# A change to a kernel

A Trainium2 kernel in Tile for eight cores. Each change is traced through the code before it is run; then its result is given, and at the end why.

## The inputs

From the reference program:

~~~python
D_MODEL = 1024
BATCH = 1
SEQ = 2048
DEPTH = 2
N_MIXERS = 3
BLOCK = 128
NORM_EPS = 1e-6
SB_HEADS = 16
SB_HEAD_DIM = 64
SB_WIDTH = SB_HEADS * SB_HEAD_DIM
MLA_HEADS = 8
MLA_NOPE_DIM = 128
MLA_ROPE_DIM = 64
MLA_QK_DIM = MLA_NOPE_DIM + MLA_ROPE_DIM
MLA_V_DIM = 128
MLA_Q_RANK = 256
MLA_KV_RANK = 128
MLA_WIDTH = MLA_HEADS * MLA_V_DIM
ROPE_THETA = 10000.0
SWA_HEADS = 16
SWA_KV_HEADS = 4
SWA_GROUP = SWA_HEADS // SWA_KV_HEADS
SWA_HEAD_DIM = 64
SWA_WINDOW = 128
SWA_WIDTH = SWA_HEADS * SWA_HEAD_DIM
kernel_name = 'hybrid_sb_mla_swa_gated_trunk'
_drawn_inputs = setup_float32
def setup_float32(seed: int = 0) -> dict:
    key = jax.random.key(0)
    ks = jax.random.split(key, 24)
    sb_in = 4 * SB_WIDTH
    mla_in = MLA_Q_RANK + MLA_KV_RANK + MLA_ROPE_DIM + MLA_WIDTH
    swa_in = SWA_WIDTH + 2 * SWA_KV_HEADS * SWA_HEAD_DIM + SWA_WIDTH
    return {
        'x': jax.random.normal(ks[0], (BATCH, SEQ, D_MODEL), jnp.float32),
        'l0_norm': _gain(ks[1], D_MODEL),
        'l0_w_in': _dense(ks[2], D_MODEL, sb_in),
        'l0_w_out': _dense(ks[3], SB_WIDTH, D_MODEL),
        'l1_norm': _gain(ks[4], D_MODEL),
        'l1_w_in': _dense(ks[5], D_MODEL, mla_in),
        'l1_q_a_norm': _gain(ks[6], MLA_Q_RANK),
        'l1_w_uq': _dense(ks[7], MLA_Q_RANK, MLA_HEADS * MLA_QK_DIM),
        'l1_kv_a_norm': _gain(ks[8], MLA_KV_RANK),
        'l1_w_ukv': _dense(ks[9], MLA_KV_RANK, MLA_HEADS * (MLA_NOPE_DIM + MLA_V_DIM)),
        'l1_q_head_norm': _gain(ks[10], MLA_QK_DIM),
        'l1_k_head_norm': _gain(ks[11], MLA_QK_DIM),
        'l1_w_out': _dense(ks[12], MLA_WIDTH, D_MODEL),
        'l2_norm': _gain(ks[13], D_MODEL),
        'l2_w_in': _dense(ks[14], D_MODEL, swa_in),
        'l2_q_head_norm': _gain(ks[15], SWA_HEAD_DIM),
        'l2_k_head_norm': _gain(ks[16], SWA_HEAD_DIM),
        'l2_sinks': 0.5 * jax.random.normal(ks[17], (SWA_HEADS,), jnp.float32),
        'l2_w_out': _dense(ks[18], SWA_WIDTH, D_MODEL),
        'l3_norm': _gain(ks[19], D_MODEL),
        'l3_w_in': _dense(ks[20], D_MODEL, sb_in),
        'l3_w_out': _dense(ks[21], SB_WIDTH, D_MODEL),
    }
def setup_float32(seed=0):
    import zlib
    import numpy as np
    out = dict(_drawn_inputs(seed))
    spreads = {}
    factors = {'l0_norm': 4.636,
     'l1_norm': 8.0,
     'l1_q_a_norm': 8.0,
     'l1_kv_a_norm': 8.0,
     'l1_q_head_norm': 8.0,
     'l1_k_head_norm': 8.0}
    for name, (base, spread) in spreads.items():
        noise = np.random.default_rng([zlib.crc32(name.encode()), seed]).standard_normal(out[name].shape)
        drawn = base * np.exp(spread * noise) if base else spread * noise
        out[name] = __import__('jax').numpy.asarray(drawn.astype(out[name].dtype))
    for name, factor in factors.items():
        out[name] = (out[name] * factor).astype(out[name].dtype)
    return out
def setup_inputs():
    return {k: jnp.asarray(v).astype(jnp.bfloat16) for k, v in setup_float32(0).items()}
~~~

## The kernel

This version passes the check below. Parts that the changes do not touch are left out, as marked.

~~~python
import math
import numpy as np
import ml_dtypes
import concourse.bass as bass
from concourse import mybir
AF = mybir.ActivationFunctionType
OP = mybir.AluOpType
AX = mybir.AxisListType
BF = mybir.dt.bfloat16
F16 = mybir.dt.float16
F32 = mybir.dt.float32
I32 = mybir.dt.int32
GROUPS = [list(range(8))]
S = 2048
D = 1024
EPS = 1e-6
CORES = ("core_a", "core_b", "hbm")
def input_shard_spec():
    return {
        "l1_w_uq": (None, CORES),
        "l1_w_ukv": (None, CORES),
    }
class _Off:
    def __init__(self, t, lo):
        self.t, self.lo = t, lo
    def __getitem__(self, idx):
        a, b, c = idx
        return self.t[a, b, c.start - self.lo:c.stop - self.lo]
def _consts():
    ident = np.eye(128, dtype=np.float32)
# ... lines 31 to 36 left out
    fold = np.tile(np.eye(64, dtype=np.float32), (2, 2))
# ... lines 38 to 42 left out
    cs = np.concatenate([cos, cos, -sin, sin], axis=0).astype(np.float32)
# ... lines 44 to 50 left out
    def __init__(self):
        self.gens = []
    def add(self, *gens):
        self.gens.extend(gens)
    def step(self, n=1):
        while n and self.gens:
            try:
                next(self.gens[0])
                n -= 1
            except StopIteration:
                self.gens.pop(0)
    def drain(self):
        self.step(10 ** 9)
def take(g, n):
    for _ in range(n):
        next(g, None)
        yield
def _space(n):
    for _ in range(n):
        yield
def kernel(tc, ins, outs):
# ... lines 72 to 76 left out
    cs_dram = nc.inline_tensor(cs_np)
    csh_dram = nc.inline_tensor(cs_np.astype(np.float16))
    pid = nc.sync.partition_id()
    with tc.sbuf_pool(name="cst", bufs=1) as cst, \
# ... lines 81 to 88 left out
        warm = cst.tile([128, 2], F32, name="warm")
        nc.vector.memset(warm[:], 0.0)
        nc.scalar.activation(warm[:, 0:1], warm[:, 1:2], AF.Softplus)
        cb = cst.tile([128, 10 * 128], BF, name="cb")
        xn = [act.tile([128, D], BF, name=f"xn{a}") for a in range(2)]
# ... lines 94 to 98 left out
        g0 = cst.tile([128, 8], BF, name="g0")
        nc.sync.dma_start(g0[:], ins["l0_norm"][:].rearrange("(k p) -> p k", p=128))
        nc.sync.dma_start(cb[:, 128:1280], c_dram[:, 128:1280])
        ident, tri, ones, sel, fold = (cb[:, 0:128], cb[:, 128:256], cb[:, 384:512], cb[:, 512:640], cb[:, 640:768])
# ... lines 103 to 106 left out
        w0 = wp.tile([128, 8, 512], BF, name="w0", tag="w0")
        def load_w0(js):
            for j in js:
                nc.sync.dma_start(
                    out=w0[:, :, j * 128:(j + 1) * 128],
                    in_=ins["l0_w_in"][:, bass.ds(pid * 128 + j * 1024, 128)].rearrange("(k p) f -> p k f", p=128))
        load_w0((0,))
        identf = cst.tile([128, 128], F32, name="identf")
        rmask = cst.tile([128, 8, 16], BF, name="rmask")
        nc.gpsimd.memset(rmask[:], 1.0)
        nc.gpsimd.memset(rmask[:, :, 0:1], 0.0)
        c64 = cst.tile([128, 1], F16, name="c64")
        nc.vector.memset(c64[:], 0.5)
        onesf = cst.tile([128, 128], F32, name="onesf")
        nc.gpsimd.memset(onesf[:], 1.0)
        def rstd(dst, ssq, dim, shape, ps=slice(0, 128)):
            xs = wk.tile(shape, F32, name=f"nx{len(cnt)}", tag=f"nx{shape[1]}", bufs=1)
            t = wk.tile(shape, F32, name=f"nt{len(cnt)}", tag=f"nt{shape[1]}", bufs=1)
            cnt.append(0)
            g = 1.0 / 0.375 ** 2
            nc.vector.tensor_scalar(xs[ps], ssq, g / dim, g * EPS, OP.mult, OP.add)
            nc.vector.tensor_scalar(dst.bitcast(I32), xs[ps].bitcast(I32), -0.5, 1597463007.0, OP.mult, OP.add)
            nc.vector.tensor_tensor(t[ps], dst, dst, OP.mult)
            nc.vector.tensor_tensor(t[ps], t[ps], xs[ps], OP.mult)
            nc.vector.scalar_tensor_tensor(t[ps], t[ps], -10.0 / 3.0, t[ps], OP.add, OP.mult)
            nc.vector.scalar_tensor_tensor(dst, t[ps], 5.0, dst, OP.add, OP.mult)
        cnt = []
        xh = [lp.tile([128, 8, 128], F16, name=f"xh{a}", tag="L") for a in range(2)]
        x01 = wp.tile([128, 2, 8, 8, 64], F16, name="x01", tag="x01")
        x23 = wp.tile([128, 2, 8, 8, 64], F16, name="x23", tag="x23")
        xc = [x01[:, 0], x01[:, 1], x23[:, 0], x23[:, 1]]
        def gather_x(c):
            with tc.collective(replica_groups=GROUPS, shared_outs=[xc[c]], sems=1) as cc:
                (r,) = cc.sems
                inc = cc.remote_dma_broadcast_einops(xc[c], xh[c // 2][:, :, (c % 2) * 64:(c % 2) * 64 + 64], remote_sem=r, repeat="R p k t -> S p R k t")
                cc.wait_inc(r, inc, acquire=[xc[c]])
        s0 = wk.tile([128, 2], F32, name="s0", tag="s0", bufs=1)
        r0 = wk.tile([128, 2], F32, name="r0", tag="r0", bufs=1)
        segs = ((0, 0, 64), (0, 64, 128), (1, 0, 128))
        for a, b, e in segs:
            junk = lp.tile([128, D], BF, name=f"junk{a}{b}", tag="L")
            nc.scalar.activation(junk[b:e, :], xn[a][b:e, :], AF.Square, accum_out=s0[b:e, a:a + 1])
        DD = {}
        def seg_scale(a, b, e):
            ps = slice(b, e)
            r = r0 if (a, b) == (0, 0) else rb
            dh = wk.tile([128, 128], F16, name=f"dh{a}{b}", tag="dg", bufs=6)
            dl = wk.tile([128, 128], F16, name=f"dl{a}{b}", tag="dg", bufs=6)
            nc.vector.tensor_scalar(dh[ps, b:e], ident[ps, b:e], r[ps, a:a + 1], None, OP.mult)
            nc.vector.scalar_tensor_tensor(dl[ps, b:e], ident[ps, b:e], r[ps, a:a + 1], dh[ps, b:e], OP.mult, OP.subtract)
            DD[a, b] = dh, dl
        def seg_turn(a, b, e):
# ... lines 159 to 162 left out
            for q in range(2):
                pp = pm.tile([128, 4, n], F32, name=f"xt{a}{b}{q}", tag="mm")
# ... lines 165 to 180 left out
        rb = wk.tile([128, 2], F32, name="rb", tag="rb", bufs=1)
# ... lines 182 to 188 left out
        qT = act.tile([128, S], F16, name="qT")
        kT = act.tile([128, S], F16, name="kT")
        sg = act.tile([128, S], F16, name="sg")
        v = act.tile([128, 16, 128], F16, name="v")
        dv = act.tile([128, 20, 128], F16, name="dv")
        v0n = act.tile([128, 128], F16, name="v0n")
        v0b = act.tile([128, 128], F32, name="v0b")
        og = act.tile([128, S], F16, name="og")
        nc.vector.memset(v0n[:], 0.0)
        mode = ["B", 0]
        def ps_tile(shape, name):
            if mode[0] == "C":
                return po.tile(shape, F32, name=name, tag="o")
            if mode[0] == "A":
                mode[1] += 1
                if mode[1] % 3 == 0:
                    return po.tile(shape, F32, name=name, tag="o")
            return pm.tile(shape, F32, name=name, tag="mm")
# ... lines 207 to 227 left out
        def delta(c):
            if c == 0:
                nc.vector.tensor_scalar(v0n[0:1, :], v[0:1, 0, :], -1.0, None, OP.mult)
                pb = pm.tile([128, 128], F32, name="pb", tag="mm")
                nc.tensor.matmul(pb[:], ones, v0n[:], start=True, stop=True)
                nc.vector.tensor_copy(v0b[:], pb[:])
            lo = 4 * c - 1 if c else 0
            for part in range(2 if c else 1):
                if part:
                    pd = (pm if c == 2 else po).tile([128, 128], F32, name=f"pd{c}1", tag="mm" if c == 2 else "o")
                    blocks = [4 * c - 1]
                else:
                    pd = pm.tile([128, 4, 128], F32, name=f"pd{c}0", tag="mm")
                    blocks = range(4 * c, 4 * c + 4)
                for b in blocks:
                    dst = pd[:] if part else pd[:, b - 4 * c, :]
                    end = b == 4 * c + 3
                    nc.tensor.matmul(dst, dif, v[:, b, :], start=True, stop=end)
                    if not end:
                        nc.tensor.matmul(dst, nxt, v[:, b + 1, :], start=False, stop=True)
                if part:
                    nc.vector.tensor_copy(dv[:, c * 5 - 1, :], pd[:])
                else:
                    nc.vector.tensor_copy(dv[:, c * 5:c * 5 + 4, :], pd[:])
            yield
        L = {}
        W = {}
        A = {}
        TH = {}
        SL = {}
        T2 = {}
        OA = {}
        def phase_a(c):
            R = 4 * c + 4
            C = po.tile([128, 4, 2, 16], F32, name=f"C{c}", tag="o")
            nc.vector.memset(C[:], 0.0)
            def colsum(j):
                lt = L[c, j]
                for tb in range(max(0, j - 4 * c), 4):
                    for h in range(2):
                        nc.tensor.matmul(C[:, tb, h, R - 1 - j:R - j], lt[:, h, tb * 128:(tb + 1) * 128], ones[:, 0:1], start=True, stop=True)
            for j in range(4 * c + 3, -1, -1):
                lo = max(0, j - 4 * c) * 128
                ts = slice(c * 512 + lo, (c + 1) * 512)
                z = pz.tile([128, 2, 512], F32, name=f"za{c}_{j}", tag="z")
# ... lines 273 to 275 left out
                if lo and c == 0:
                    lt = lp.tile([128, 2, 512], F16, name=f"L{c}_{j}", tag="L")
                elif lo:
                    lt = _Off(lp.tile([128, 2, 512 - lo], F16, name=f"L{c}_{j}", tag=f"L{lo}", bufs=1), lo)
                else:
                    lt = lp.tile([128, 2, 512], F16, name=f"L{c}_{j}", tag="L")
                nc.scalar.activation(lt[:, :, lo:512], z[:, :, lo:512], AF.Softplus, scale=0.125)
                if j >= 4 * c:
                    blk = lt[:, :, lo:lo + 128]
                    (nc.vector if c >= 2 else nc.gpsimd).tensor_tensor(blk, blk, upper.unsqueeze(1).to_broadcast([128, 2, 128]), OP.mult)
                L[c, j] = lt
                if j + 2 <= 4 * c + 3:
# ... lines 288 to 291 left out
            cum = wk.tile([128, 128], F32, name=f"cum{c}", tag="cum", bufs=2)
# ... lines 293 to 296 left out
        def phase_b(c):
            R = 4 * c + 4
            w = wk.tile([128, 4, 2, 17], F32, name=f"w{c}", tag="w", bufs=2)
            acc = wk.tile([128, 4, 2, 64], F32, name=f"acc{c}", tag="acc", bufs=2)
            ah = wk.tile([128, 4, 128], F16, name=f"ah{c}", tag="ah", bufs=2)
            A[c] = ah
            pend = []
            def setup():
                wv = w[:].rearrange("p t h r -> p (t h) r")
                nc.gpsimd.memset(wv[:, :, 0:1], 1.0)
                nc.scalar.activation(wv[:, :, 1:R + 1], W[c][:].rearrange("p (a r) -> p a r", a=8)[:, :, 0:R], AF.Exp, scale=-1.0)
                nc.vector.tensor_tensor(acc[:], v0b[:].rearrange("p (h d) -> p h d", h=2).unsqueeze(1).to_broadcast([128, 4, 2, 64]),
                                        w[:, :, :, R:R + 1].to_broadcast([128, 4, 2, 64]), OP.mult)
                nc.gpsimd.tensor_tensor(acc[:], acc[:], v[:, 4 * c:4 * c + 4, :].rearrange("p t (h d) -> p t h d", h=2), OP.add)
            def av(j, at):
                i = j - 4 * c
                lo = max(0, i)
                o = po.tile([128, 4, 2, 64], F32, name=f"o{c}_{j}", tag="o")
                jc, ji = j // 4, j % 4
                slot = jc * 5 + (3 if i == 3 else 4 if ji == 3 else ji)
                for tb in range(lo, 4):
                    for h in range(2):
                        nc.tensor.matmul(o[:, tb, h, :], at[:, h, tb * 128:(tb + 1) * 128], dv[:, slot, h * 64:(h + 1) * 64],
                                         start=True, stop=True)
                tmp = wk.tile([128, 4, 2, 64], F16, name=f"tm{c}_{j}", tag="tmp", bufs=5)
                nc.vector.tensor_tensor(tmp[:, lo:4], o[:, lo:4], w[:, lo:4, :, R - 1 - j:R - j].to_broadcast([128, 4 - lo, 2, 64]),
                                        OP.mult)
                if c and j < 2:
                    T2.setdefault(c, []).append(tmp)
                    return
                dst = acc[:, lo:4] if j != (2 if c else 0) else ah[:].rearrange("p t (h d) -> p t h d", h=2)
                (nc.vector if c == 3 and j == 2 else nc.gpsimd).tensor_tensor(dst, acc[:, lo:4], tmp[:, lo:4], OP.add)
            for j in range(4 * c + 3, -1, -1):
                i = j - 4 * c
                lo = max(0, i) * 128
                z = pz.tile([128, 2, 512], F32, name=f"zb{c}_{j}", tag="z")
                lt = L.pop((c, j))
                for h in range(2):
                    nc.tensor.matmul(z[:, h, lo:512], tri, lt[:, h, lo:512], start=True, stop=True)
                at = wk.tile([128, 2, 512], F16, name=f"at{c}_{j}", tag="at", bufs=3)
                nc.scalar.activation(at[:, :, lo:512], z[:, :, lo:512], AF.Exp)
# ... lines 338 to 347 left out
            th = wk.tile([128, 512], F16, name=f"th{c}", tag="th")
# ... lines 349 to 352 left out
        def finish_b(c):
            cs = slice(c * 512, (c + 1) * 512)
            sl = wk.tile([128, 512], F16, name=f"sl{c}", tag="sl")
            SL[c] = sl
            nc.vector.scalar_tensor_tensor(sl[:], TH[c][:], 1.0, sg[:, cs], OP.add, OP.mult)
            yield
        def finish_c(c):
            cs = slice(c * 512, (c + 1) * 512)
            sl = SL[c]
            ah = A[c]
            ot = pm.tile([128, 4, 128], F32, name=f"ot{c}", tag="mm")
            for t in range(4):
                parts = [ah[:, t, :]] + [p[:, t].rearrange("p h d -> p (h d)") for p in T2.get(c, [])]
                for n, p in enumerate(parts):
                    nc.tensor.matmul(ot[:, t, :], p, ident, start=(n == 0), stop=(n == len(parts) - 1))
            nc.vector.scalar_tensor_tensor(og[:, cs], ot[:].rearrange("p t f -> p (t f)"), 0.5, sl[:], OP.mult, OP.mult)
            OA[c] = exchange(f"oa{c}", og[:, cs].rearrange("p (s f) -> p s f", s=8), rearrange="R p S f -> S p R f",
                             shape=[128, 8, 64], bufs=2)
            yield
        def exchange(name, src, dt=F16, rearrange=None, repeat=None, shape=None, dst=None, tag=None, bufs=1):
            if dst is None:
                dst = wp.tile(shape, dt, name=name, tag=tag or "x" + name[:2], bufs=bufs)[:]
            with tc.collective(replica_groups=GROUPS, shared_outs=[dst], sems=1) as cc:
                (r,) = cc.sems
                inc = cc.remote_dma_broadcast_einops(dst, src, remote_sem=r, rearrange=rearrange, repeat=repeat)
                cc.wait_inc(r, inc, acquire=[dst])
            return dst
        wq = wp.tile([128, 2, 256], BF, name="wq")
        wkv = wp.tile([128, 256], BF, name="wkv")
        w1 = wp.tile([128, 8, 1536], BF, name="w1", tag="w1")
        wo0 = wp.tile([128, 8, D], BF, name="wo0", tag="wo")
        csk = cst.tile([128, 4, 64], F32, name="csk")
        gqa = cst.tile([128, 2], BF, name="gqa")
        gkva = cst.tile([128, 1], BF, name="gkva")
        g1 = cst.tile([128, 8], BF, name="g1")
        gn = cst.tile([128, 1], F32, name="gn")
        K = {}
        def hold(dst, srct):
            nc.gpsimd.tensor_copy(dst, srct)
        def load_small():
            uq = ins["l1_w_uq"][:, :].rearrange("(k p) f -> p k f", p=128)
            nc.sync.dma_start(out=wq[:, :, 0:192], in_=uq)
            nc.sync.dma_start(out=wq[:, :, 192:224], in_=uq[:, :, 160:192])
            nc.sync.dma_start(out=wq[:, :, 224:256], in_=uq[:, :, 128:160])
            nc.sync.dma_start(out=wkv[:], in_=ins["l1_w_ukv"][:, :])
            nc.sync.dma_start(gqa[:], ins["l1_q_a_norm"][:].rearrange("(k p) -> p k", p=128))
            nc.sync.dma_start(gkva[:], ins["l1_kv_a_norm"][:].rearrange("(k p) -> p k", p=128))
            nc.sync.dma_start(g1[:], ins["l1_norm"][:].rearrange("(k p) -> p k", p=128))
            nc.sync.dma_start(identf[:], id_dram[:, :])
            for c in range(4):
                nc.sync.dma_start(csk[:, c, :], cs_dram[:, bass.ds(pid * 64 + c * 512, 64)])
            rope_parts = [(128, 192), (160, 192), (128, 160)]
            for name, src_name, parts in (("gqn", "l1_q_head_norm", [(0, 128)]), ("gkn", "l1_k_head_norm", [(0, 128)]),
                                          ("gqr", "l1_q_head_norm", rope_parts), ("gkr", "l1_k_head_norm", rope_parts)):
                t = cst.tile([128, 1], BF, name=name)
                p = 0
                for a, b in parts:
                    nc.sync.dma_start(t[p:p + b - a, :], ins[src_name][a:b].unsqueeze(1))
                    p += b - a
                K[name] = t
        def convert_small():
            for name in ("gqn", "gkn", "gqr", "gkr"):
                t32 = cst.tile([128, 1], F32, name=name + "f")
                nc.gpsimd.tensor_copy(t32[:], K[name][:])
                K[name] = t32
            nc.gpsimd.tensor_tensor(gn[:], K["gqn"][:], K["gkn"][:], OP.mult)
            nc.gpsimd.tensor_scalar(csk[:], csk[:], K["gkr"][:, 0:1], None, OP.mult)
            nc.gpsimd.tensor_tensor(gn[:], K["gqn"][:], K["gkn"][:], OP.mult)
        def load_wo(dst, name):
            for q in range(4):
                nc.sync.dma_start(out=dst[:, 2 * q:2 * q + 2, :],
                                  in_=ins[name][256 * q:256 * q + 256, :].rearrange("(k p) f -> p k f", p=128))
        def load_w1():
            wi = ins["l1_w_in"][:, :].rearrange("(k p) f -> p k f", p=128)
            nc.sync.dma_start(out=w1[:, :, 0:448], in_=wi[:, :, 0:448])
            nc.sync.dma_start(out=w1[:, :, 448:480], in_=wi[:, :, 416:448])
            nc.sync.dma_start(out=w1[:, :, 480:512], in_=wi[:, :, 384:416])
            for q in range(4):
                nc.sync.dma_start(out=w1[:, :, 512 + 256 * q:768 + 256 * q], in_=wi[:, :, 448 + 256 * q:704 + 256 * q])
        gm = og
        X = {}
        G = {}
        def late_tiles():
            nonlocal x1, vm, qn, qr, kn, kr
            t = wp.tile([128, 4096], F16, name="late", tag="w0")
            x1 = t[:, 0:2048].rearrange("p (c m t) -> p c m t", c=4, m=8)
            vm = t[:, 2048:4096].rearrange("p (b f) -> p b f", b=16)
            t = wp.tile([128, 4, 2048], F16, name="qk", tag="x23")
            qn, qr, kn, kr = (t[:, i] for i in range(4))
        x1 = vm = qn = qr = kn = kr = None
        def mla_in(c):
            oa = OA[c]
            a, e = c // 2, c % 2
            tail = c == 3
            sq = wk.tile([128, 8, 64], BF, name=f"sq1{c}", tag="sq1", bufs=1)
            x1g = wk.tile([128, 8, 64], F16, name=f"x1g{c}", tag="x1g", bufs=2)
            pp = ps_tile([128, 8, 64], f"op{c}")
            for m in range(8):
                nc.tensor.matmul(pp[:, m, :], xn[a][:, m * 128:(m + 1) * 128], ident[:, e * 64:e * 64 + 64], start=True, stop=False)
                for k in range(8):
                    nc.tensor.matmul(pp[:, m, :], wo0[:, k, m * 128:(m + 1) * 128], oa[:, k, :], start=False, stop=(k == 7))
                if m == 3:
                    yield
            nc.vector.tensor_tensor(x1g[:], pp[:], g1[:].unsqueeze(2).to_broadcast([128, 8, 64]), OP.mult)
            nc.scalar.activation(sq[:], pp[:], AF.Square)
            (nc.scalar.copy if c % 2 else nc.vector.tensor_copy)(x1[:, c], pp[:])
            yield
            r1 = wk.tile([128, 64], F32, name=f"r1{c}", tag="r1", bufs=2)
            pay = wk.tile([128, 5, 64], F16, name=f"pay{c}", tag="pay", bufs=1)
            gt = wk.tile([128, 8, 64], F16, name=f"gt{c}", tag="gt", bufs=3)
            pl = ps_tile([128, 4, 64], f"pl{c}")
            for m in range(4):
                for k in range(8):
                    nc.tensor.matmul(pl[:, m, :], w1[:, k, m * 128:(m + 1) * 128], x1g[:, k, :], start=(k == 0), stop=(k == 7))
            yield
            ps = (pm.tile([128, 64], F32, name=f"ssq1{c}", tag="mm") if tail else ps_tile([128, 64], f"ssq1{c}"))
# ... lines 469 to 471 left out
            lat = wk.tile([128, 4, 64], F32, name=f"lat{c}", tag="lat", bufs=1)
            nc.vector.tensor_tensor(lat[:], pl[:], r1[:].unsqueeze(1).to_broadcast([128, 4, 64]), OP.mult)
            sq2 = wk.tile([128, 4, 64], BF, name=f"sq2{c}", tag="sq2", bufs=1)
            nc.vector.tensor_tensor(sq2[:], lat[:], lat[:], OP.mult)
            kc = wk.tile([128, 64], F16, name=f"kc{c}", tag="kc", bufs=1)
            nc.vector.tensor_tensor(kc[:], lat[:, 3, :], csk[:, c, :], OP.mult)
            pg = ps_tile([128, 8, 64], f"pg{c}")
            def gates(ms):
                for m in ms:
                    for k in range(8):
                        nc.tensor.matmul(pg[:, m, :], w1[:, k, 512 + m * 128:512 + (m + 1) * 128], x1g[:, k, :],
                                         start=(k == 0), stop=(k == 7))
            gates(range(4))
# ... lines 485 to 488 left out
            ps2 = ps_tile([128, 4, 64], f"ssq2{c}")
            nc.tensor.matmul(ps2[:, 0, :], ones, sq2[:, 0, :], start=True, stop=False)
            nc.tensor.matmul(ps2[:, 0, :], ones, sq2[:, 1, :], start=False, stop=True)
            nc.tensor.matmul(ps2[:, 1, :], ones, sq2[:, 2, :], start=True, stop=False)
            nc.tensor.matmul(ps2[:, 1, :], ones, sq2[:, 2, :], start=False, stop=True)
            nc.tensor.matmul(ps2[:, 2, :], sel, sq2[:, 3, :], start=True, stop=True)
            nc.tensor.matmul(ps2[:, 3, :], fold, kc[:], start=True, stop=True)
            r2 = wk.tile([128, 128], F32, name=f"r2{c}", tag="r2", bufs=1)
            nc.vector.tensor_scalar(pay[:, 4, :], ps2[:, 2, :], 1.0 / 64, None, OP.mult)
# ... lines 498 to 501 left out
            nc.vector.scalar_tensor_tensor(pay[:, 2, :], lat[:, 2, :], gkva[:, 0:1], r2[:, 64:128], OP.mult, OP.mult)
            X[c] = exchange(f"la{c}", pay[:], repeat="R p f t -> S p R f t", shape=[128, 8, 5, 64], bufs=2)
            G[c] = gt
            yield
        def mla_gate(c):
            gt = G[c]
            tt = wk.tile([128, 8, 64], F16, name=f"tt{c}", tag="tt", bufs=1)
            nc.scalar.activation(tt[:], gt[:], AF.Tanh, scale=0.5)
            nc.vector.scalar_tensor_tensor(gt[:], tt[:], 1.0, gt[:], OP.add, OP.mult)
            G[c] = exchange(f"ga{c}", gt[:], rearrange="R p S f -> S p R f", shape=[128, 8, 64], bufs=4)
            yield
        sc = 1.0 / math.sqrt(192.0)
        rqc = act.tile([128, 16], F32, name="rqc")
        CSQ = {}
        def up_ps(c, shape, name):
            if c < 3:
                return ps_tile(shape, name)
            return po.tile(shape, F32, name=name, tag="o")
        def load_csq(c):
            CSQ[c] = wk.tile([128, 512], F32, name=f"csq{c}", tag="csq", bufs=1)
            nc.sync.dma_start(CSQ[c][:], cs_dram[:, c * 512:(c + 1) * 512])
        def mla_up(c):
            la = X[c]
            tail = c == 3
            cs = slice(c * 512, (c + 1) * 512)
            csq = CSQ.pop(c)
            kv = wk.tile([128, 2, 8, 64], F16, name=f"kv{c}", tag="kv", bufs=1)
            nc.gpsimd.tensor_copy(kv[:, 0], la[:, :, 2, :])
            nc.gpsimd.tensor_copy(kv[:, 1], la[:, :, 4, :])
            kvl, pe = (kv[:, i].rearrange("p r t -> p (r t)") for i in range(2))
            pn = up_ps(c, [128, 512], f"pn{c}")
            for k in range(2):
                nc.tensor.matmul(pn[:], wq[:, k, 0:128], la[:, :, k, :], start=(k == 0), stop=(k == 1))
            s1 = wk.tile([128, 512], BF, name=f"s1{c}", tag="th")
            nc.scalar.activation(s1[:], pn[:], AF.Square)
            if tail:
                nc.vector.tensor_scalar(qn[:, cs], pn[:], gn[:, 0:1], None, OP.mult)
            else:
                nc.scalar.activation(qn[:, cs], pn[:], AF.Copy, scale=gn[:, 0:1])
            pr = up_ps(c, [128, 512], f"pr{c}")
            for k in range(2):
                nc.tensor.matmul(pr[:], wq[:, k, 128:256], la[:, :, k, :], start=(k == 0), stop=(k == 1))
            s2 = wk.tile([128, 512], BF, name=f"s2{c}", tag="sl")
            nc.scalar.activation(s2[:], pr[:], AF.Square)
            nc.vector.scalar_tensor_tensor(qr[:, cs], pr[:], K["gqr"][:, 0:1], csq[:], OP.mult, OP.mult)
            if c < 3:
                load_csq(c + 1)
            yield
            pk = up_ps(c, [128, 512], f"pkn{c}")
            nc.tensor.matmul(pk[:], wkv[:, 0:128], la[:, :, 2, :], start=True, stop=True)
            s3 = wk.tile([128, 512], BF, name=f"s3{c}", tag="th")
            nc.scalar.activation(s3[:], pk[:], AF.Square)
            kt = wk.tile([128, 512], F32, name=f"kt{c}", tag="kt", bufs=1)
            (nc.vector.tensor_copy if c == 1 else nc.scalar.copy)(kt[:], pk[:])
            yield
            ps = up_ps(c, [128, 8], f"psq{c}")
            for t in range(4):
                ts = slice(t * 128, (t + 1) * 128)
                nc.tensor.matmul(ps[:, t:t + 1], s1[:, ts], ones[:, 0:1], start=True, stop=False)
                nc.tensor.matmul(ps[:, t:t + 1], s2[:, ts], sel[:, 0:1], start=False, stop=True)
                nc.tensor.matmul(ps[:, 4 + t:5 + t], s3[:, ts], ones[:, 0:1], start=True, stop=False)
                nc.tensor.matmul(ps[:, 4 + t:5 + t], pe[:, ts], c64[:], start=False, stop=True)
            rr = wk.tile([128, 8], F32, name=f"rr{c}", tag="rr")
            rstd(rr[:], ps[:], 192, [128, 8])
            dgs = []
            for t in range(4):
                dgk = wk.tile([128, 128], F32, name=f"dgk{c}{t}", tag="dgk", bufs=4)
# ... lines 569 to 572 left out
            for t in range(4):
                nc.tensor.matmul(pv[:, t, :], kvl[:, t * 128:(t + 1) * 128], wkv[:, 128:256], start=True, stop=True)
            (nc.scalar.copy if tail or c == 0 else nc.vector.tensor_copy)(vm[:, c * 4:c * 4 + 4, :], pv[:])
            yield
            yield
            prk = up_ps(c, [128, 512], f"prk{c}")
            for t in range(4):
                nc.tensor.matmul(prk[:, t * 128:(t + 1) * 128], onesf[:], dgs[t][:], start=True, stop=True)
            nc.vector.tensor_tensor(kn[:, cs], kt[:], prk[:], OP.mult)
            nc.vector.tensor_tensor(kr[:, cs].rearrange("p (a b) -> p a b", a=8), la[:, :, 3, :],
                                    prk[:].rearrange("p (a b) -> p a b", a=8), OP.mult)
            yield
        P = {}
        done = set()
        Z = {}
        E = []
        def attn_mm(tb, u):
            n = (tb + 1) * 128
            ts = slice(tb * 128, (tb + 1) * 128)
            w = min(1024, n - u * 1024)
            if n <= 512:
                z = pm.tile([128, 512], F32, name=f"s{tb}_{u}", tag="mm")
            else:
                z = pz.tile([128, 1024], F32, name=f"s{tb}_{u}", tag="z")
            for b in range(0, w, 512):
                e = min(512, w - b)
                ks = slice(u * 1024 + b, u * 1024 + b + e)
                last = u * 1024 + b + e == n
                nc.tensor.matmul(z[:, b:b + e], qn[:, ts], kn[:, ks], start=True, stop=False)
                nc.tensor.matmul(z[:, b:b + e], qr[:, ts], kr[:, ks], start=False, stop=not last)
                if last:
                    nc.tensor.matmul(z[:, b + e - 128:b + e], ident, causal, start=False, stop=True)
            Z[tb, u] = z
        def attn_s(tb, u):
            n = (tb + 1) * 128
            ts = slice(tb * 128, (tb + 1) * 128)
            w = min(1024, n - u * 1024)
            if u == 0:
                P[tb] = (wk.tile([128, 2], F32, name=f"nm{tb}", tag="nm", bufs=12), wk.tile([128, 2], F32, name=f"sm{tb}", tag="sm", bufs=12), [])
# ... lines 612 to 615 left out
            mx = wk.tile([128, 1], F32, name=f"mx{tb}{u}", tag="mx")
            nc.vector.reduce_max(mx[:], z[:, 0:w], axis=AX.X)
            nc.vector.tensor_scalar(nm[:, u:u + 1], mx[:], rqc[:, tb:tb + 1], -1.0, OP.mult, OP.mult)
            pu = lp.tile([128, 1024], F16, name=f"p{tb}_{u}", tag="L")
# ... lines 620 to 622 left out
        def attn_n1(tb):
            nm, sm, p = P[tb]
            dg = []
            f = nn = None
            if len(p) == 2:
                nn = wk.tile([128, 1], F32, name=f"nn{tb}", tag="nn", bufs=10)
                nc.vector.tensor_tensor(nn[:], nm[:, 0:1], nm[:, 1:2], OP.min)
                f = wk.tile([128, 2], F32, name=f"f{tb}", tag="f", bufs=10)
            P[tb] = (nm, sm, p, dg, f, nn)
        def attn_n2(tb):
            nm, sm, p, dg, f, nn = P[tb]
            if f is not None and tb not in done:
                done.add(tb)
                nc.scalar.activation(f[:], nm[:], AF.Exp, bias=nn[:, 0:1], scale=-1.0)
        def attn_n3(tb):
            attn_n2(tb)
            nm, sm, p, dg, f, nn = P[tb]
            dg.extend(wk.tile([128, 128], F16, name=f"dg{tb}{u}", tag="dg", bufs=6) for u in range(len(p)))
            rs = wk.tile([128, 2], F32, name=f"rs{tb}", tag="rs", bufs=4)
            if f is not None:
                nc.vector.scalar_tensor_tensor(sm[:], sm[:], 1.0, f[:], OP.mult, OP.mult, accum_out=rs[:, 0:1])
                nc.vector.reciprocal(rs[:, 0:1], rs[:, 0:1])
                for u in range(2):
                    (nc.gpsimd if u else nc.vector).tensor_scalar(dg[u][:], ident, f[:, u:u + 1], rs[:, 0:1], OP.mult, OP.mult)
            else:
                nc.vector.reciprocal(rs[:, 0:1], sm[:, 0:1])
                nc.vector.tensor_scalar(dg[0][:], ident, rs[:, 0:1], None, OP.mult)
        O = {}
        def attn_t(tb, u):
            p, dg = P[tb][2:4]
            nb = min(8, tb + 1 - 8 * u)
            pt = lp.tile([128, 8, 128], F16, name=f"pt{tb}_{u}", tag="L")
            for b0 in range(0, nb, 4):
                b1 = min(nb, b0 + 4)
                pp = pm.tile([128, 4, 128], F32, name=f"tp{tb}_{u}{b0}", tag="mm")
                for b in range(b0, b1):
                    nc.tensor.matmul(pp[:, b - b0, :], p[u][:, b * 128:(b + 1) * 128], dg[u][:], start=True, stop=True)
                (nc.scalar.copy if b0 == 0 else nc.vector.tensor_copy)(pt[:, b0:b1, :], pp[:, 0:b1 - b0, :])
            O[tb, u] = pt
        def attn_o(tb, u):
            pt = O.pop((tb, u))
            nb = min(8, tb + 1 - 8 * u)
            if u == 0:
                O[tb] = po.tile([128, 128], F32, name=f"om{tb}", tag="o")
            o = O[tb]
            last = u == tb // 8
            for b in range(nb):
                nc.tensor.matmul(o[:], vm[:, 8 * u + b, :], pt[:, b, :], start=(u == 0 and b == 0), stop=(last and b == nb - 1))
            if last:
                ts = slice(tb * 128, (tb + 1) * 128)
                nc.vector.scalar_tensor_tensor(gm[:, ts], o[:], 0.5, G[tb // 4][:].rearrange("p r t -> p (r t)")[:, (tb % 4) * 128:(tb % 4 + 1) * 128], OP.mult, OP.mult)
        def units_of(tbs):
            return [(tb, u) for tb in tbs for u in range(tb // 8 + 1)]
        def attn_first(tbs, late=False):
            prev = None
            for tb, u in units_of(tbs):
                if prev is not None:
                    attn_n2(prev)
                    prev = None
                if late and E:
                    E.pop()()
                attn_s(tb, u)
                if not late:
                    E.pop()()
                if u == tb // 8:
                    attn_n1(tb)
                    prev = tb
                yield
            if E:
                E.pop()()
            attn_n2(prev)
        def attn_second(tbs):
            us = units_of(tbs)
            n = len(us)
            for k in range(n + 2):
                if k < n and us[k][1] == 0:
                    attn_n3(us[k][0])
                if 1 <= k <= n:
                    attn_t(*us[k - 1])
                if k >= 2:
                    attn_o(*us[k - 2])
                yield
        def attn(tbs, lag=4, late=False):
            a, b = attn_first(tbs, late), attn_second(tbs)
            n = len(units_of(tbs))
            for k in range(n + lag + 2):
                if k >= lag - 1:
                    next(b, None)
                if k <= n:
                    next(a, None)
                yield
        def mla_out(c):
            ob = exchange(f"ob{c}", gm[:, c * 512:(c + 1) * 512].rearrange("p (s f) -> p s f", s=8),
                          rearrange="R p S f -> S p R f", shape=[128, 8, 64], tag="xoa", bufs=2)
            yield
            if c % 2 == 0:
                YB[0] = wp.tile([128, 2, 8, 512], BF, name=f"yb{c}", tag=("wo", "w1")[c // 2])
            hs = 2 if c == 3 else 1
            pps = [po.tile([128, 512 // hs], F32, name=f"fo{c}{h}", tag="o") for h in range(hs)]
            for h in range(hs):
                for m in range(4 // hs):
                    for n in range(2):
                        nc.tensor.matmul(pps[h][n * 64:n * 64 + 64, m * 128:(m + 1) * 128], x1[:, c, n * 4 + h * 2 + m, :], ident,
                                         start=(m == 0), stop=False, skip_group_check=True)
            yield
            w = 512 // hs
            for h in range(hs):
                fs = slice(h * w, h * w + w)
                pp = pps[h]
                for k in range(8):
                    for n in range(2):
                        nc.tensor.matmul(pp[n * 64:n * 64 + 64, :], ob[:, k, :], wo1[:, k, n * 512 + h * w:n * 512 + h * w + w],
                                         start=False, stop=(k == 7), skip_group_check=True)
                    if k == 3:
                        yield
                y = wk.tile([128, w], BF, name=f"y{c}{h}", tag="ah", bufs=2)
                nc.vector.tensor_copy(y[:], pp[:])
                ya = exchange(f"ya{c}{h}", y[:], dt=BF, repeat="R p f -> S p R f", dst=YB[0][:, c % 2, :, fs])
                for n in range(2):
                    nc.sync.dma_start(
                        out=out[0, c * 512:(c + 1) * 512, n * 512 + h * w:n * 512 + h * w + w].rearrange("(r t) f -> t r f", r=8),
                        in_=ya[n * 64:n * 64 + 64])
            yield
        YB = [None]
        id_dram = nc.inline_tensor(np.eye(128, dtype=np.float32))
        F = _Fill()
        def main(gen, n):
            for _ in gen:
                F.step(n)
        def step(g, n=1):
            for _ in range(n):
                next(g, None)
# ... lines 755 to 759 left out
        F.drain()
        hold(wq[0:1, 0, 0:1], x23[0:1, 1, 0, 0, 0:1])
        load_small()
        hold(wo0[0:1, :, 0:1], x23[0:1, 1, 0, 0, 0:8].unsqueeze(2))
        load_wo(wo0, "l0_w_out")
        hold(w1[0:1, 0, 0:1536:256], x23[0:1, 1, 0, 0, 0:6])
        load_w1()
        wo1 = wp.tile([128, 8, D], BF, name="wo1", tag="x01")
        load_wo(wo1, "l1_w_out")
        F.add(take(p2, 1), delta(1), p2)
        main(phase_a(1), 1)
# ... lines 771 to 782 left out
        def after_p3():
            late_tiles()
            yield
        i0 = mla_in(0)
        F.add(after_p3(), take(i0, 2), finish_c(1), i0)
        main(phase_a(2), 1)
        mode[0] = "B"
        u0, i1 = mla_up(0), mla_in(1)
        F.add(mla_gate(0), take(i1, 2), _space(1), take(i1, 3), take(u0, 2), i1, u0)
        main(phase_b(2), 1)
        F.drain()
        mode[0] = "A"
        u1 = mla_up(1)
        F.add(finish_b(2), _space(1), take(u1, 2), finish_c(2), u1, mla_in(2))
        main(phase_a(3), 1)
        mode[0] = "B"
        a0 = attn(range(4))
        F.add(mla_gate(1), mla_gate(2), mla_up(2), a0)
        st = attn((4, 5, 6, 7, 8, 9, 10, 11, 15, 14, 13, 12), 4)
        for k, _ in enumerate(phase_b(3)):
            F.step(1)
            if k >= 15:
                attn_mm(k - 11, 0)
            if k == 15:
                step(st)
        F.drain()
        mode[0] = "C"
        m3, u3, o0, o1, o2, o3 = mla_in(3), mla_up(3), mla_out(0), mla_out(1), mla_out(2), mla_out(3)
        seq = [(o0, 1), (finish_b(3), 9), (finish_c(3), 9), (st, 3),
               (m3, 2), (st, 1), (m3, 1), (m3, 1), (st, 1), (m3, 1), (m3, 1), (o0, 2), (m3, 9),
               (mla_gate(3), 9), (st, 1), (o0, 9), (u3, 2), (st, 1), (u3, 1), (st, 2), (o1, 1), (st, 1), (u3, 9),
               (st, 2), (o1, 1), (st, 1), (o1, 9), (st, 3), (o2, 1), (st, 1), (o2, 9), (st, 99), (o3, 9)]
        for g, n in seq:
            step(g, n)
~~~

## The check

Each version is built for the chip and then run in the instruction-level simulator with its race detector on. The run must end, and the outputs must be finite and agree with the reference within bounds. A version can fail by a data race, a semaphore race, a deadlock, NaN or inf, wrong values, a read of memory that it has not written, or a refusal by the build. The simulator fills memory that was never written with NaN and refuses most reads of bytes that still belong to an earlier tile. Tile gives a tile its slot at its first write; tiles of one tag take their slots in the order in which the code first writes them, while other ready work may be reordered; a deadlock over slots is found when the kernel is built.

## Change 1, to the kernel above

~~~diff
--- before.py
+++ after.py
@@ -365,7 +365,12 @@
                 parts = [ah[:, t, :]] + [p[:, t].rearrange("p h d -> p (h d)") for p in T2.get(c, [])]
                 for n, p in enumerate(parts):
                     nc.tensor.matmul(ot[:, t, :], p, ident, start=(n == 0), stop=(n == len(parts) - 1))
-            nc.vector.scalar_tensor_tensor(og[:, cs], ot[:].rearrange("p t f -> p (t f)"), 0.5, sl[:], OP.mult, OP.mult)
+            if c < 3:
+                nc.vector.scalar_tensor_tensor(og[:, cs], ot[:].rearrange("p t f -> p (t f)"), 0.5, sl[:], OP.mult, OP.mult)
+            else:
+                nc.vector.scalar_tensor_tensor(og[:, cs].rearrange("p (s h f) -> p h s f", s=8, h=2),
+                                               ot[:].rearrange("p (h t) (s f) -> p h (t s) f", h=2, s=4), 0.5,
+                                               sl[:].rearrange("p (h s f) -> p h s f", h=2, s=8), OP.mult, OP.mult)
             OA[c] = exchange(f"oa{c}", og[:, cs].rearrange("p (s f) -> p s f", s=8), rearrange="R p S f -> S p R f",
                              shape=[128, 8, 64], bufs=2)
             yield
@@ -399,8 +404,10 @@
             nc.sync.dma_start(gkva[:], ins["l1_kv_a_norm"][:].rearrange("(k p) -> p k", p=128))
             nc.sync.dma_start(g1[:], ins["l1_norm"][:].rearrange("(k p) -> p k", p=128))
             nc.sync.dma_start(identf[:], id_dram[:, :])
-            for c in range(4):
+            for c in range(3):
                 nc.sync.dma_start(csk[:, c, :], cs_dram[:, bass.ds(pid * 64 + c * 512, 64)])
+            for h in range(2):
+                nc.sync.dma_start(csk[:, 3, h * 32:h * 32 + 32], cs_dram[:, bass.ds(pid * 32 + 1536 + h * 256, 32)])
             rope_parts = [(128, 192), (160, 192), (128, 160)]
             for name, src_name, parts in (("gqn", "l1_q_head_norm", [(0, 128)]), ("gkn", "l1_k_head_norm", [(0, 128)]),
                                           ("gqr", "l1_q_head_norm", rope_parts), ("gkr", "l1_k_head_norm", rope_parts)):
@@ -525,13 +532,17 @@
             tail = c == 3
             cs = slice(c * 512, (c + 1) * 512)
             csq = CSQ.pop(c)
-            kv = wk.tile([128, 2, 8, 64], F16, name=f"kv{c}", tag="kv", bufs=1)
-            nc.gpsimd.tensor_copy(kv[:, 0], la[:, :, 2, :])
-            nc.gpsimd.tensor_copy(kv[:, 1], la[:, :, 4, :])
-            kvl, pe = (kv[:, i].rearrange("p r t -> p (r t)") for i in range(2))
+            def lv(k):
+                return la[:, :, k, :].rearrange("p r (h t) -> p h r t", h=2) if tail else la[:, :, k, :]
+            def nat(ap):
+                return ap.rearrange("p (h r t) -> p h r t", h=2, r=8) if tail else ap.rearrange("p (r t) -> p r t", r=8)
+            kv = wk.tile([128, 2, 512], F16, name=f"kv{c}", tag="kv", bufs=1)
+            nc.gpsimd.tensor_copy(nat(kv[:, 0]), lv(2))
+            nc.gpsimd.tensor_copy(nat(kv[:, 1]), lv(4))
+            kvl, pe = kv[:, 0], kv[:, 1]
             pn = up_ps(c, [128, 512], f"pn{c}")
             for k in range(2):
-                nc.tensor.matmul(pn[:], wq[:, k, 0:128], la[:, :, k, :], start=(k == 0), stop=(k == 1))
+                nc.tensor.matmul(pn[:], wq[:, k, 0:128], lv(k), start=(k == 0), stop=(k == 1))
             s1 = wk.tile([128, 512], BF, name=f"s1{c}", tag="th")
             nc.scalar.activation(s1[:], pn[:], AF.Square)
             if tail:
@@ -540,7 +551,7 @@
                 nc.scalar.activation(qn[:, cs], pn[:], AF.Copy, scale=gn[:, 0:1])
             pr = up_ps(c, [128, 512], f"pr{c}")
             for k in range(2):
-                nc.tensor.matmul(pr[:], wq[:, k, 128:256], la[:, :, k, :], start=(k == 0), stop=(k == 1))
+                nc.tensor.matmul(pr[:], wq[:, k, 128:256], lv(k), start=(k == 0), stop=(k == 1))
             s2 = wk.tile([128, 512], BF, name=f"s2{c}", tag="sl")
             nc.scalar.activation(s2[:], pr[:], AF.Square)
             nc.vector.scalar_tensor_tensor(qr[:, cs], pr[:], K["gqr"][:, 0:1], csq[:], OP.mult, OP.mult)
@@ -548,7 +559,7 @@
                 load_csq(c + 1)
             yield
             pk = up_ps(c, [128, 512], f"pkn{c}")
-            nc.tensor.matmul(pk[:], wkv[:, 0:128], la[:, :, 2, :], start=True, stop=True)
+            nc.tensor.matmul(pk[:], wkv[:, 0:128], lv(2), start=True, stop=True)
             s3 = wk.tile([128, 512], BF, name=f"s3{c}", tag="th")
             nc.scalar.activation(s3[:], pk[:], AF.Square)
             kt = wk.tile([128, 512], F32, name=f"kt{c}", tag="kt", bufs=1)
@@ -579,8 +590,7 @@
             for t in range(4):
                 nc.tensor.matmul(prk[:, t * 128:(t + 1) * 128], onesf[:], dgs[t][:], start=True, stop=True)
             nc.vector.tensor_tensor(kn[:, cs], kt[:], prk[:], OP.mult)
-            nc.vector.tensor_tensor(kr[:, cs].rearrange("p (a b) -> p a b", a=8), la[:, :, 3, :],
-                                    prk[:].rearrange("p (a b) -> p a b", a=8), OP.mult)
+            nc.vector.tensor_tensor(nat(kr[:, cs]), lv(3), nat(prk[:]), OP.mult)
             yield
         P = {}
         done = set()
@@ -670,7 +680,14 @@
                 nc.tensor.matmul(o[:], vm[:, 8 * u + b, :], pt[:, b, :], start=(u == 0 and b == 0), stop=(last and b == nb - 1))
             if last:
                 ts = slice(tb * 128, (tb + 1) * 128)
-                nc.vector.scalar_tensor_tensor(gm[:, ts], o[:], 0.5, G[tb // 4][:].rearrange("p r t -> p (r t)")[:, (tb % 4) * 128:(tb % 4 + 1) * 128], OP.mult, OP.mult)
+                b = tb % 4
+                if tb < 12:
+                    nc.vector.scalar_tensor_tensor(gm[:, ts], o[:], 0.5, G[tb // 4][:].rearrange("p r t -> p (r t)")[:, b * 128:b * 128 + 128],
+                                                   OP.mult, OP.mult)
+                else:
+                    h, s0 = b // 2, (b % 2) * 4
+                    nc.vector.scalar_tensor_tensor(gm[:, ts].rearrange("p (s f) -> p s f", s=4), o[:].rearrange("p (s f) -> p s f", s=4), 0.5,
+                                                   G[3][:, s0:s0 + 4, h * 32:h * 32 + 32], OP.mult, OP.mult)
         def units_of(tbs):
             return [(tb, u) for tb in tbs for u in range(tb // 8 + 1)]
         def attn_first(tbs, late=False):
@@ -711,38 +728,38 @@
                 if k <= n:
                     next(a, None)
                 yield
-        def mla_out(c):
-            ob = exchange(f"ob{c}", gm[:, c * 512:(c + 1) * 512].rearrange("p (s f) -> p s f", s=8),
-                          rearrange="R p S f -> S p R f", shape=[128, 8, 64], tag="xoa", bufs=2)
+        def mla_out(c, h=0):
+            w = 32 if c == 3 else 64
+            ng = 128 // w
+            nw = D // ng
+            t0 = c * 512 + h * 256
+            ob = exchange(f"ob{c}{h}", gm[:, t0:t0 + 8 * w].rearrange("p (s f) -> p s f", s=8),
+                          rearrange="R p S f -> S p R f", shape=[128, 8, w], tag="xob" if c == 3 else "xoa", bufs=2)
             yield
             if c % 2 == 0:
-                YB[0] = wp.tile([128, 2, 8, 512], BF, name=f"yb{c}", tag=("wo", "w1")[c // 2])
-            hs = 2 if c == 3 else 1
-            pps = [po.tile([128, 512 // hs], F32, name=f"fo{c}{h}", tag="o") for h in range(hs)]
-            for h in range(hs):
-                for m in range(4 // hs):
-                    for n in range(2):
-                        nc.tensor.matmul(pps[h][n * 64:n * 64 + 64, m * 128:(m + 1) * 128], x1[:, c, n * 4 + h * 2 + m, :], ident,
-                                         start=(m == 0), stop=False, skip_group_check=True)
-            yield
-            w = 512 // hs
-            for h in range(hs):
-                fs = slice(h * w, h * w + w)
-                pp = pps[h]
-                for k in range(8):
-                    for n in range(2):
-                        nc.tensor.matmul(pp[n * 64:n * 64 + 64, :], ob[:, k, :], wo1[:, k, n * 512 + h * w:n * 512 + h * w + w],
-                                         start=False, stop=(k == 7), skip_group_check=True)
-                    if k == 3:
-                        yield
-                y = wk.tile([128, w], BF, name=f"y{c}{h}", tag="ah", bufs=2)
-                nc.vector.tensor_copy(y[:], pp[:])
-                ya = exchange(f"ya{c}{h}", y[:], dt=BF, repeat="R p f -> S p R f", dst=YB[0][:, c % 2, :, fs])
-                for n in range(2):
-                    nc.sync.dma_start(
-                        out=out[0, c * 512:(c + 1) * 512, n * 512 + h * w:n * 512 + h * w + w].rearrange("(r t) f -> t r f", r=8),
-                        in_=ya[n * 64:n * 64 + 64])
-            yield
+                YB[0] = wp.tile([128, 2, 4096], BF, name=f"yb{c}", tag=("wo", "w1")[c // 2])
+            pp = po.tile([128, nw], F32, name=f"fo{c}{h}", tag="o")
+            for m in range(nw // 128):
+                for n in range(ng):
+                    nc.tensor.matmul(pp[n * w:n * w + w, m * 128:(m + 1) * 128], x1[:, c, n * (nw // 128) + m, h * 32:h * 32 + w], ident,
+                                     start=(m == 0), stop=False, skip_group_check=True, **tp(w, n))
+            yield
+            for k in range(8):
+                for n in range(ng):
+                    nc.tensor.matmul(pp[n * w:n * w + w, :], ob[:, k, :], wo1[:, k, n * nw:(n + 1) * nw],
+                                     start=False, stop=(k == 7), skip_group_check=True, **tp(w, n))
+                if k == 3:
+                    yield
+            y = wk.tile([128, nw], BF, name=f"y{c}{h}", tag="ah", bufs=2)
+            nc.vector.tensor_copy(y[:], pp[:])
+            yb = YB[0][:, c % 2, h * 2048:h * 2048 + 8 * nw].rearrange("p (r f) -> p r f", r=8)
+            ya = exchange(f"ya{c}{h}", y[:], dt=BF, repeat="R p f -> S p R f", dst=yb)
+            for n in range(ng):
+                nc.sync.dma_start(out=out[0, t0:t0 + 8 * w, n * nw:(n + 1) * nw].rearrange("(r t) f -> t r f", r=8),
+                                  in_=ya[n * w:n * w + w])
+            yield
+        def tp(w, n):
+            return {}
         YB = [None]
         id_dram = nc.inline_tensor(np.eye(128, dtype=np.float32))
         F = _Fill()
@@ -764,6 +781,8 @@
         load_wo(wo0, "l0_w_out")
         hold(w1[0:1, 0, 0:1536:256], x23[0:1, 1, 0, 0, 0:6])
         load_w1()
+        for h in range(2):
+            nc.sync.dma_start(out=xn[1][64 + h * 32:96 + h * 32, :], in_=x[0, bass.ds(pid * 32 + 1536 + h * 256, 32), :])
         wo1 = wp.tile([128, 8, D], BF, name="wo1", tag="x01")
         load_wo(wo1, "l1_w_out")
         F.add(take(p2, 1), delta(1), p2)
@@ -807,10 +826,10 @@
                 step(st)
         F.drain()
         mode[0] = "C"
-        m3, u3, o0, o1, o2, o3 = mla_in(3), mla_up(3), mla_out(0), mla_out(1), mla_out(2), mla_out(3)
+        m3, u3, o0, o1, o2, oa, ob = mla_in(3), mla_up(3), mla_out(0), mla_out(1), mla_out(2), mla_out(3, 1), mla_out(3, 0)
         seq = [(o0, 1), (finish_b(3), 9), (finish_c(3), 9), (st, 3),
                (m3, 2), (st, 1), (m3, 1), (m3, 1), (st, 1), (m3, 1), (m3, 1), (o0, 2), (m3, 9),
                (mla_gate(3), 9), (st, 1), (o0, 9), (u3, 2), (st, 1), (u3, 1), (st, 2), (o1, 1), (st, 1), (u3, 9),
-               (st, 2), (o1, 1), (st, 1), (o1, 9), (st, 3), (o2, 1), (st, 1), (o2, 9), (st, 99), (o3, 9)]
+               (st, 2), (o1, 1), (st, 1), (o1, 9), (st, 3), (o2, 1), (st, 1), (o2, 9), (st, 3), (oa, 1), (st, 1), (oa, 9), (st, 99), (ob, 9)]
         for g, n in seq:
             step(g, n)
~~~

### Trace

1. Hunks in order.
 - `finish_c`: for c=3 the `og` write becomes a permuted four-dimension access.
 - `load_small`: `csk[:, 3]` is filled by two 32-column DMAs.
 - `mla_up`: `kv` becomes [128, 2, 512]; `lv` and `nat` permute the tail's matmul operands, copies and `kr` product.
 - `attn_o`: for tb ≥ 12 the gate read is `G[3][:, s0:s0+4, h*32:h*32+32]`.
 - `mla_out(c, h)`: c=3 is run twice, 32 tokens per core, four output groups of 32 PSUM partitions, new tag `xob`, and `YB[0]` flattened to [128, 2, 4096]. `tp` returns `{}`.
 - Two DMAs reload `xn[1][64:128]`.
 - `seq`: `oa` is `mla_out(3, 1)`, `ob` is `mla_out(3, 0)`.

2. Does the `og` permutation agree with the new token ownership? Core s owns tokens 1536 + h*256 + s*32 + f. The output view `p (s h f) -> p h s f` has steps h=32, s=64, f=1. `ot` token (h*2+t)*128 + s'*32 + f maps to h, (t s') = 0..7, f. For t=1, s'=0, h=0 the token is 128 and the core is 4, and 4*32 = 128. `sl` splits as h=2, s=8, f=32 in natural order. All three shapes are [128, 2, 8, 32], so the values are right.

3. Is that access legal for `scalar_tensor_tensor` on VectorE? `ot` and `sl` collapse to one run of 512. The output (2, step 32), (8, step 64), (32, step 1) does not collapse, since 8*64 is not 32. The earlier call wrote a flat run. The Trainium skill's page on DVE operands says the layout with three 3-D patterns has no immediate, and this instruction carries 0.5. It does not give the pattern width of this instruction's own layout. A refusal here is possible and remains unproved.

4. `csk` and `xn`: for h=0, pid=7 the table columns are 1760..1791; for h=1, 2016..2047, the end of the 2048. Destination columns are 0..31 and 32..63. The `xn` rows are 64..95 and 96..127 from the same token starts. `mla_in(3)` has a=1, e=1 and reads `ident[:, 64:128]`, selecting exactly those rows. `mla_in(2)` selects rows 0..63, and the others meet zero weights, finite in either order. Layer 0's readers of `xn[1]` come earlier in the visible order (`F.drain()` precedes), and Tile orders write after read. The name `x` is bound in omitted lines, as `out` is, so that binding cannot be checked here.

5. `mla_up(3)`: `la` is [128, 8, 5, 64]. `lv(k)` gives h step 32, r step 320, t step 1, in natural token order h*256 + r*32 + t. The moving operand has 2*8*32 = 512 columns, one bank. `nat(kv[:, 0])` writes all 512 columns on GpSimd from SBUF before `kvl` and `pe` read them. `kr` uses `nat` for output and `prk`, `lv(3)` for input, on VectorE with one PSUM input. Three free dimensions fit the three-D layout of `tensor_tensor`. `csq` stays natural. For c<3 both helpers give the old views.

6. `attn_o` gate: tb=12 gives b=0, h=0, s0=0; tb=13 gives h=0, s0=4; tb=14 gives h=1, s0=0; tb=15 gives h=1, s0=4. Token s*32+f of half h sits at `G[3][:, s, h*32+f]`. The views are [128, 4, 32], two free dimensions. The local name `s0` shadows the outer tile only inside `attn_o`, which assigns it before reading. `b` is reassigned after its loop. This agrees.

7. Is `gm` for blocks 14 and 15 written before `oa` exchanges it? `units_of` gives 4 + 8 + 8 = 20 units; (14, 1) has index 15. `attn_second` runs `attn_o` for index j-2, so j=17, and with lag 4 it starts at k=3, so k=20, the 21st step of `st`. Steps: 1 in phase_b, then 3, 1, 1, 1, 1, 2, 1, 2, 1, 3, 1 make 18, and the new `(st, 3)` makes 21. The exchange is issued just after its last writer. `ob` follows `(st, 99)`, when blocks 12 and 13 are done.

8. Slots: `(st, 1)` next writes `om13`, held until step 23, while `oa` writes `fo31`. Neither group waits on the other's result: `fo31` needs `x1`, `ob` and `wo1`; `om13` needs `pt` and `vm`. `o2` meets the same pattern with `om15`. The `po` depth is left out; two live tiles were already needed there. `xob` adds 2 * 8*32*2 = 1024 bytes per partition, too small to weigh.

9. `YB`: h=0 uses 0..2047 and h=1 2048..4095 of row 1; c=2 uses all of row 0. `ya` [128, 8, 256] feeds four DMAs of 32 partitions, output rows t0 + r*32 + t, columns n*256. All 512 rows by 1024 columns are covered.

10. PSUM in `mla_out(3, h)`: w=32, ng=4, nw=256. `pp[n*w:n*w+w]` starts at partitions 0, 32, 64, 96. At m=0 `start=True` clears only the bank and its own quadrant, as the Trainium skill's page on PSUM has it; m=1 finds clear bits in columns 128..255 and overwrites; the k loop then accumulates. Numerically sound. The four groups are one row tile, so row tiles do not collide.

11. Is each start accepted without a position? Formerly the starts were 0 and 64. Now n=1 starts at 32 and n=3 at 96, each 32 wide. The Trainium skill's page on TensorE lists 0/32/64/96 as column-tile starts and requires the tile position to match the operands, so the hardware form is legal. But the call passes `**tp(w, n)`, and `return {}` supplies nothing, so the position must be derived by the builder from the output's start. That hook takes exactly the arguments a column position n*w needs and yields none. Starts 32 and 96 are the new cases with no printed line giving their position. If the builder derives only some starts, the first matmul with a start that it does not derive stops the build.

12. Forecast. The data mapping, ordering counts, bits and output coverage agree, so wrong values, races and unwritten reads look unlikely. Two places remain open, both settled at build: the matmul at start partition 96 with an empty `tp`, and the uncollapsible three-dimension output of `scalar_tensor_tensor` with an immediate. Neither is certain from printed lines, yet both fail the same way and before any run. A build refusal is the more likely outcome, first at one of these.

Verdict before the run: the build refuses it (chance of passing: 32 in 100).

### Result

The version was refused by the build.

~~~text
AssertionError: scalar_tensor_tensor: out lowers to [[2048, 128], [32, 2], [64, 8], [1, 32]], which has 3 free dimensions of more than one element; the compiler back end takes at most two besides the partition dimension (contiguous dimensions merge: slice or rearrange the operand so that they do, or issue one scalar_tensor_tensor per outer index) (the compiler back end: "ScalarTensorTensor instruction requires 2D or 3D inputs")
~~~

## Trying a fix

Step 3 of the trace named this operand. In the message, [32, 2], [64, 8] and [1, 32] are the h, s and f dimensions of the c = 3 output view of `og`, three that cannot merge against a limit of two. One call per h leaves two free dimensions and keeps the permuted layout.

~~~diff
--- before.py
+++ after.py
@@ -369,7 +369,8 @@
                 nc.vector.scalar_tensor_tensor(og[:, cs], ot[:].rearrange("p t f -> p (t f)"), 0.5, sl[:], OP.mult, OP.mult)
             else:
-                nc.vector.scalar_tensor_tensor(og[:, cs].rearrange("p (s h f) -> p h s f", s=8, h=2),
-                                               ot[:].rearrange("p (h t) (s f) -> p h (t s) f", h=2, s=4), 0.5,
-                                               sl[:].rearrange("p (h s f) -> p h s f", h=2, s=8), OP.mult, OP.mult)
+                for h in range(2):
+                    nc.vector.scalar_tensor_tensor(og[:, cs].rearrange("p (s f) -> p s f", s=8)[:, :, h * 32:h * 32 + 32],
+                                                   ot[:, 2 * h:2 * h + 2, :].rearrange("p t (s f) -> p (t s) f", s=4), 0.5,
+                                                   sl[:, h * 256:h * 256 + 256].rearrange("p (s f) -> p s f", s=8), OP.mult, OP.mult)
             OA[c] = exchange(f"oa{c}", og[:, cs].rearrange("p (s f) -> p s f", s=8), rearrange="R p S f -> S p R f",
                              shape=[128, 8, 64], bufs=2)
~~~

Each call writes [64, 8], [1, 32], two free dimensions, and reads 256 contiguous columns of `ot` and of `sl`, so this refusal should go. The two calls together cover all 512 columns with the same values, and no tile is added. The gate read in `attn_o` already has two free dimensions. The main risk is a second refusal that this one hid: the matmuls into PSUM partitions 96 to 127 with an empty `tp`. Chance of passing: 42 in 100.

The patched version was refused by the build.

~~~text
ValueError: Not enough space for pool "lp" with 29 kb per partition, max_allocated=0 in MemoryType.SB. There was 28.09375 kb per partition left
Pool allocated at kernel.py:84
~~~

### A second try, on top of the first

The run shows that the first fault is gone and that it hid another, one of space. The message says that pool `lp` wants 29 kb per partition where 28.09375 are left, so 0.90625 kb, 928 bytes, are missing. The change's new tag `xob` in `mla_out` takes 2 slots of 8 * 32 * 2 = 512 bytes, 1024 bytes in all. `kv`, `YB[0]` and the other changed tiles grow nothing. Step 8 called these bytes too small to weigh. Without them 29.09375 kb are left. A repair has to free at least 928 bytes, so `bufs=1` for `xob` would not do. The tag `xoa` already has two slots of 1024 bytes, and by the time `ob31` and `ob30` are made, `seq` has issued the readers of `ob1` and `ob2`. Both halves can go there.

~~~diff
--- before.py
+++ after.py
@@ -736,5 +736,5 @@
             t0 = c * 512 + h * 256
             ob = exchange(f"ob{c}{h}", gm[:, t0:t0 + 8 * w].rearrange("p (s f) -> p s f", s=8),
-                          rearrange="R p S f -> S p R f", shape=[128, 8, w], tag="xob" if c == 3 else "xoa", bufs=2)
+                          rearrange="R p S f -> S p R f", shape=[128, 8, w], tag="xoa", bufs=2)
             yield
             if c % 2 == 0:
~~~

The 1024 bytes return and `lp` fits with 96 bytes to spare. `ob31` follows `ob1` in its slot and `ob30` follows `ob2`; the matmuls that read those come earlier in `seq`, so no cycle over slots is seen. Pool sizes are likely settled only after every call is recorded, so the matmuls at partition 96 were likely accepted already. What remains is a later objection to that start, or a race in the doubled last exchange. Chance of passing: 77 in 100.

The patched version passed the check.

The run confirms both patches together and leaves open the partition 96 doubt only in so far as the patched version was not run on a chip. The patch cures both faults for the check. It gives up the separate slots of `xob`: the last two `ob` exchanges of `mla_out` now wait for earlier readers in `xoa`. The tries' `ob1` and `ob2` are named `ob10` and `ob20` by `name=f"ob{c}{h}"`. No other place needs mending.

## Why change 1 failed

Neighbouring dimensions merge only when the outer step equals the inner step times the inner count. At most two free dimensions may remain after merging for this instruction; that limit comes from the build's message. Before the change, every `c` wrote a flat `og[:, cs]`, which is one run.

The second fault has its own rule: all SBUF pools that are open together share one space per partition, and a new tag takes its slots for the whole life of its pool, however late in the program it is first used. The earlier kernel put every `ob` tile of `mla_out` in `xoa`, whose slots were already paid for.

On a chip. The build refuses this version, so no program exists and nothing reaches a chip.

The trace in hindsight. The forecast of a build refusal was right. Step 3 decided it: it showed that the output does not collapse, but left the limit open; the message supplies it. Steps 2 and 7 hold. Step 8 counted the bytes of `xob` rightly but called them "too small to weigh" with no line giving the free space; the first try's run shows that they do not fit. Step 11's rival doubt, the matmuls starting at partitions 32 and 96 with an empty `tp`, did not come true: neither patch touches those lines, and the patched version builds and passes. Step 12 ranked that doubt level with step 3's, partly a guess about the builder, and missed the space. Step 4's binding of `x` and step 8's `po` depth rested on left-out lines.

To carry over. When a flat `scalar_tensor_tensor` operand becomes a permuted view, merge its dimensions by step and count and check that at most two free ones remain, for the output as well as the inputs. Weigh a new tag's slots against the free space, or reuse a tag whose readers are done.
